# A change to a kernel

A Trainium2 kernel in Tile. Each change is traced through the code before it is run; then its result is given, and at the end why.

## The inputs

From the reference program:

~~~python
D_MODEL = 1024
BATCH = 1
SEQ = 2048
DEPTH = 1
CHUNK = 128
MIX_WIDTH = D_MODEL
GMLP_WIDTH = MIX_WIDTH // 2
GMLP_GROUP_DIM = 128
N_GMLP_GROUPS = GMLP_WIDTH // GMLP_GROUP_DIM
RET_WIDTH = MIX_WIDTH - GMLP_WIDTH
RET_HEAD_DIM = 128
N_RET_HEADS = RET_WIDTH // RET_HEAD_DIM
ROPE_THETA = 10000.0
EPS = 1e-6
PROJ_SIZES = [GMLP_WIDTH, GMLP_WIDTH, GMLP_WIDTH, RET_WIDTH, RET_WIDTH, RET_WIDTH, RET_WIDTH]
PROJ_WIDTH = sum(PROJ_SIZES)
PROJ_SPLITS = [int(i) for i in np.cumsum(PROJ_SIZES)[:-1]]
kernel_name = "hybrid_gmlp_retention_adaln_block"
_first_inputs = setup_inputs
_narrow_inputs = setup_inputs
_drawn_inputs = setup_inputs
def setup_inputs(seed: int = 0) -> dict:
    key = jax.random.key(seed)
    ks = jax.random.split(key, 14)
    f32 = jnp.float32
    x = jax.random.normal(ks[0], (BATCH, SEQ, D_MODEL), f32)
    c = jax.random.normal(ks[1], (BATCH, D_MODEL), f32)
    positions = jnp.broadcast_to(jnp.arange(SEQ, dtype=jnp.int32)[None, :], (BATCH, SEQ))
    w_ada = jax.random.normal(ks[2], (DEPTH, D_MODEL, 3 * D_MODEL), f32) * (0.5 * D_MODEL ** -0.5)
    b_ada = jax.random.normal(ks[3], (DEPTH, 3 * D_MODEL), f32) * 0.02
    g_pre = 1.0 + 0.02 * jax.random.normal(ks[4], (DEPTH, D_MODEL), f32)
    w_in = jax.random.normal(ks[5], (DEPTH, D_MODEL, PROJ_WIDTH), f32) * (D_MODEL ** -0.5)
    gmlp_ln_g = 1.0 + 0.02 * jax.random.normal(ks[6], (DEPTH, GMLP_WIDTH), f32)
    gmlp_ws = jax.random.normal(ks[7], (DEPTH, N_GMLP_GROUPS, CHUNK, CHUNK), f32) * (CHUNK ** -0.5)
    gmlp_bs = 1.0 + 0.02 * jax.random.normal(ks[8], (DEPTH, N_GMLP_GROUPS, CHUNK), f32)
    ret_gn_g = 1.0 + 0.02 * jax.random.normal(ks[9], (DEPTH, RET_WIDTH), f32)
    w_out = jax.random.normal(ks[10], (DEPTH, MIX_WIDTH, D_MODEL), f32) * (MIX_WIDTH ** -0.5)
    g_post = 1.0 + 0.02 * jax.random.normal(ks[11], (DEPTH, D_MODEL), f32)
    return {"x": x, "c": c, "positions": positions, "w_ada": w_ada, "b_ada": b_ada,
            "g_pre": g_pre, "w_in": w_in, "gmlp_ln_g": gmlp_ln_g, "gmlp_ws": gmlp_ws,
            "gmlp_bs": gmlp_bs, "ret_gn_g": ret_gn_g, "w_out": w_out, "g_post": g_post}
def setup_inputs(seed=0):
    import zlib
    import numpy as np
    out = dict(_first_inputs(seed))
    spreads = {}
    factors = {'g_pre': 5.906, 'gmlp_ln_g': 8.0, 'gmlp_bs': 8.0, 'ret_gn_g': 8.0, 'g_post': 8.0}
    for name, (base, spread) in spreads.items():
        noise = np.random.default_rng([zlib.crc32(name.encode()), seed]).standard_normal(out[name].shape)
        drawn = base * np.exp(spread * noise) if base else spread * noise
        out[name] = __import__('jax').numpy.asarray(drawn.astype(out[name].dtype))
    for name, factor in factors.items():
        out[name] = (out[name] * factor).astype(out[name].dtype)
    return out
def setup_inputs(seed=0):
    out = dict(_narrow_inputs(seed))
    wider = {'gmlp_ln_g': 6.14, 'gmlp_bs': 4.86, 'ret_gn_g': 12.0, 'g_post': 3.34}
    for name, times in wider.items():
        mean = out[name].mean()
        out[name] = (mean + times * (out[name] - mean)).astype(out[name].dtype)
    return out
def setup_inputs(seed=0):
    import zlib
    import numpy as np
    out = dict(_drawn_inputs(seed))
    spreads = {}
    factors = {}
    for name, (base, spread) in spreads.items():
        noise = np.random.default_rng([zlib.crc32(name.encode()), seed]).standard_normal(out[name].shape)
        drawn = base * np.exp(spread * noise) if base else spread * noise
        out[name] = __import__('jax').numpy.asarray(drawn.astype(out[name].dtype))
    for name, factor in factors.items():
        out[name] = (out[name] * factor).astype(out[name].dtype)
    return out
~~~

## The kernel

This version passes the check below. Parts that the changes do not touch are left out, as marked.

~~~python
import math
from contextlib import ExitStack
import numpy as np
import concourse.bass as bass
import concourse.tile as tile
from concourse import mybir
from concourse._compat import with_exitstack
F32 = mybir.dt.float32
F32R = mybir.dt.float32r
BF16 = mybir.dt.bfloat16
I32 = mybir.dt.int32
AF = mybir.ActivationFunctionType
ALU = mybir.AluOpType
PSUM = bass.MemoryType.PSUM
ORDERED = {mybir.EngineType.PE, mybir.EngineType.DVE, mybir.EngineType.Activation,
           mybir.EngineType.Pool}
P = 128
D = 1024
SEQ = 2048
KB = D // P
HEADS = 4
GROUPS = 4
HALF = SEQ // 2
NCH = HALF // P
QUAD = 4
QT = QUAD * P
XBUF = (9, 3)
# ... lines 28 to 33 stand in the diff
C3 = float(np.float32(2 * math.pi - C1 - float(np.float32(2 * math.pi - C1))))
INV2PI = 1.0 / (2 * math.pi)
def _cut(v, step):
    hi = math.floor(v / step) * step
    return hi, v - hi
def _wrapped(v):
    from fractions import Fraction
    two_pi = Fraction(314159265358979323846264338327950288419716939937510, 10 ** 50) * 2 \
        / Fraction(1)
    n = round(Fraction(v) / two_pi)
# ... lines 44 to 46 left out
class Slots:
# ... lines 48 to 50 left out
    def at(self, delay, fn):
        self.due.setdefault(self.now + delay, []).append(fn)
    def tick(self):
        self.now += 1
        for fn in self.due.pop(self.now - 1, []):
            fn()
    def flush(self):
        while self.due:
            self.tick()
@with_exitstack
def tile_hybrid_layer(ctx: ExitStack, tc, x, xt, wm, wg, win, wout, wst, cols, rows, pos, cst, invf,
                      out):
    nc = tc.nc
    V, S, G, T, SP = nc.vector, nc.scalar, nc.gpsimd, nc.tensor, nc.sync
    const = ctx.enter_context(tc.tile_pool(name="const", bufs=1))
    hpool = ctx.enter_context(tc.tile_pool(name="hpool", bufs=1))
    wpool = ctx.enter_context(tc.tile_pool(name="wpool", bufs=16))
    k2 = ctx.enter_context(tc.tile_pool(name="k2", bufs=9))
    small = ctx.enter_context(tc.tile_pool(name="small", bufs=3))
    ps_m = ctx.enter_context(tc.tile_pool(name="ps_m", bufs=4, space=PSUM))
    ps_s = ctx.enter_context(tc.tile_pool(name="ps_s", bufs=4, space=PSUM))
    slots = Slots()
    ctx.enter_context(tc.manual_schedule(engines=ORDERED))
    cols_t = const.tile([P, 36], F32, name="cols_t")
    SP.dma_start(cols_t, cols)
    cst_t = const.tile([P, 264], F32, name="cst_t")
# ... lines 77 to 84 stand in the diff
    S.activation(sc, cols_t[:, 0:8], AF.Silu)
    b1 = const.tile([P, KB], F32, name="b1")
    V.tensor_scalar(b1, cols_t[:, 16:24], 1.0, None, ALU.add)
    ss2 = const.tile([P, 2, NCH], F32, name="ss2")
    rs2 = const.tile([P, NCH], F32, name="rs2")
    a_col = const.tile([P, KB], F32, name="a_col")
    s_col = const.tile([P, KB], F32, name="s_col")
    wst_t = const.tile([P, GROUPS, P], F32, name="wst_t")
    bs_b = const.tile([P, GROUPS, P], F32, name="bs_b")
    gn_b = const.tile([P, HEADS, P], F32, name="gn_b")
    gg = const.tile([P, D], F32, name="gg")
    posf = const.tile([P, SEQ // P], F32, name="posf")
    invf_b = const.tile([P, 64], F32, name="invf_b")
    cos_t = const.tile([P, NCH, 64], F32, name="cos_t")
    sin_t = const.tile([P, NCH, 2, 64], F32, name="sin_t")
    raw, blocks = {}, {}
# ... lines 101 to 107 left out
    def wdma(i):
        if i >= 2 * PER_HALF or i in raw or i in blocks:
            return
        raw[i] = wpool.tile([P, 512], F32, name=f"wr{i}", tag="wr", bufs=4)
        SP.dma_start(raw[i], wsrc(i))
    def wsplit(i, eng=V, gap=1):
        wdma(i)
        r = raw.pop(i)
        hi = wpool.tile([P, 512], F32R, name=f"wh{i}", tag="wh")
        lo = wpool.tile([P, 512], F32R, name=f"wl{i}", tag="wl")
        blocks[i] = (hi, lo)
        S.copy(hi, r)
        def rest():
            eng.tensor_tensor(lo, r, hi.bitcast(F32), ALU.subtract)
        if gap:
            slots.at(gap - 1, rest)
        else:
            rest()
    def mm3(ps, l, r, first, last):
        T.matmul(ps, l[0], r[0], start=first, stop=False)
        T.matmul(ps, l[0], r[1], start=False, stop=False)
        T.matmul(ps, l[1], r[0], start=False, stop=last)
    worder = [i + KB * j for i in range(KB) for j in range(2)] + list(range(2 * KB, 2 * PER_HALF))
    done = [0]
    def pump(eng=V, gap=1, ahead=3):
        if done[0] < len(worder):
            wsplit(worder[done[0]], eng, gap)
            done[0] += 1
# ... lines 136 to 148 stand in the diff
        G.tensor_tensor(rs, rs, nhalf[:, 0:n], ALU.pow)
    def xdiag(rs):
# ... lines 151 to 157 stand in the diff
        SP.dma_start(xx, x[row:row + P, hf * 512:(hf + 1) * 512])
        jk = k2.tile([P, 512], BF16, name="xj", tag="k2")
        S.activation(jk, xx, AF.Square, scale=1.0 / 32.0, accum_out=ss2[:, hf, ch:ch + 1])
    def xfull():
# ... lines 162 to 174 stand in the diff
        SP.dma_start(t, xt[half * 2 + q, kb])
        return t
    def hnew(half, q, kb):
        hi = hpool.tile([P, QT], F32R, name=f"hh{half}{q}{kb}", tag=f"hh{q}{kb}")
# ... lines 179 to 185 stand in the diff
            V.scalar_tensor_tensor(xk, xk, a, rb, ALU.mult, ALU.mult)
        else:
            G.tensor_tensor(xk, xk, rb, ALU.mult)
# ... lines 189 to 194 stand in the diff
        def rest():
            if on_v:
                V.scalar_tensor_tensor(lo, xk, b, hi.bitcast(F32), ALU.add, ALU.subtract)
            else:
                V.tensor_tensor(lo, xk, hi.bitcast(F32), ALU.subtract)
        slots.at(gaps[0] - 1, middle)
        slots.at(gaps[1] - 1, rest)
    def hchunk(half, ch, kb):
        hi, lo = hT[half, ch // QUAD, kb]
        c = slice((ch % QUAD) * P, (ch % QUAD + 1) * P)
        return hi[:, c], lo[:, c]
    def tables(half):
        todo = []
        def t(name):
            return k2.tile([P, NCH, 64], F32, name=name, tag="k2")
        ang, m1, lo, m0 = (t(n) for n in ("ang", "m1", "lo", "m0"))
        nn, r = cos_t, sin_t[:, :, 0, :]
        pb = posf[:, half * NCH:(half + 1) * NCH].unsqueeze(2).broadcast_to([P, NCH, 64])
        fb = invf_b.unsqueeze(1).broadcast_to([P, NCH, 64])
        def rnd(dst, src, scale):
            todo.append(lambda: V.tensor_scalar(dst, src, scale, MAGIC, ALU.mult, ALU.add))
            todo.append(lambda: V.tensor_scalar(dst, dst, MAGIC, None, ALU.subtract))
        def axpy(dst, m, k, y):
            todo.append(lambda: V.scalar_tensor_tensor(dst, m, k, y, ALU.mult, ALU.add))
        todo.append(lambda: V.tensor_tensor(ang, pb, fb, ALU.mult))
        rnd(m1, ang, 2.0 ** -12)
        axpy(lo, m1, -(2.0 ** 12), ang)
# ... lines 222 to 224 left out
        rnd(nn, lo, INV2PI)
        axpy(r, nn, -C1, lo)
        axpy(r, nn, -C2, r)
        axpy(r, nn, -C3, r)
        t0 = lo
        todo.append(lambda: V.tensor_scalar(t0, m2, D21A, None, ALU.mult))
        axpy(t0, m0, D12A, t0)
        rnd(nn, t0, INV2PI)
        axpy(t0, nn, -C1, t0)
        todo.append(lambda: V.tensor_tensor(r, r, t0, ALU.add))
# ... lines 235 to 238 left out
        s1, c1 = m1, lo
        LIM = 3.1415925
        def wrap(dst, src):
            rnd(nn, src, INV2PI)
            axpy(dst, nn, -C1, src)
            axpy(dst, nn, -C2, dst)
            todo.append(lambda: V.tensor_scalar(dst, dst, LIM, -LIM, ALU.min, ALU.max))
        wrap(s1, r)
        todo.append(lambda: V.tensor_scalar(r, s1, math.pi / 2, None, ALU.add))
        wrap(c1, r)
        todo.append(lambda: S.activation(cos_t, c1, AF.Sin))
        todo.append(lambda: S.activation(sin_t[:, :, 1, :], s1, AF.Sin))
# ... lines 251 to 257 stand in the diff
        nb = small.tile([P, GROUPS], F32, name="nbv", bufs=4)
        box = {}
        def stats():
            for g in range(GROUPS):
                V.bn_stats(st[:, g, :], ps[:, g * P:(g + 1) * P])
            for g in range(GROUPS):
                V.bn_aggr(mv[:, g, :], st[:, g, :])
        def root():
            rsqrt_eps(rs, mv[:, :, 1], GROUPS)
        def norm():
            vh = box["vh"] = k2.tile([P, GROUPS, P], F32, name="vh", tag="k2")
            V.scalar_tensor_tensor(nb, mv[:, :, 0], -1.0, rs, ALU.mult, ALU.mult)
            for g in range(GROUPS):
                S.activation(vh[:, g, :], ps[:, g * P:(g + 1) * P], AF.Identity,
                             bias=nb[:, g:g + 1], scale=rs[:, g:g + 1])
        def mix():
            mx = box["mx"] = ps_s.tile([P, GROUPS, P], F32, name="mx", tag="sm")
            for g in range(GROUPS):
                T.matmul(mx[:, g, :], box["vh"][:, g, :], wst_t[:, g, :], start=True, stop=True)
        def into_y():
            y = yT[half, ch // QUAD]
            for g in range(GROUPS):
                V.scalar_tensor_tensor(y[:, ch % QUAD, g, :], box["mx"][:, g, :],
                                       cols_t[:, 32 + g:33 + g], bs_b[:, g, :], ALU.mult, ALU.add)
        for t, fn in zip(when, (stats, root, norm, mix, into_y)):
            slots.at(t, fn)
    def ug_small(half, q, g, pu, pg, when=(0, 1, 4)):
        us = k2.tile([P, QUAD, P], F32, name="us", tag="k2")
        def gate():
            S.activation(us, pg.rearrange("p (c t) -> p c t", c=QUAD), AF.Silu)
        def both():
            V.tensor_tensor(us, us, pu.rearrange("p (c t) -> p c t", c=QUAD), ALU.mult)
        def into_y():
            y = yT[half, q][:, :, g, :]
            G.tensor_tensor(y, y, us, ALU.mult)
        for t, fn in zip(when, (gate, both, into_y)):
            slots.at(t, fn)
    state = {}
    yq = {}
    def ret_small(pool, half, h, ch, ps):
        A = pool.tile([P, 4, 64], F32, name="rA", tag="rA", bufs=2)
# ... lines 299 to 307 left out
        final = half == 1 and ch == NCH - 1
# ... lines 309 to 318 left out
        rs = small.tile([P, 1], F32, name="grs")
        box = {}
# ... lines 321 to 330 left out
        def turn():
            tp = box["tp"] = ps_s.tile([P, 512], F32, name="tp", tag="sm")
            T.transpose(tp[:, 0:P], rot[:, 0:P], ident)
            T.transpose(tp[:, P:2 * P], rot[:, P:2 * P], ident)
            if not final:
                kv = box["kv"] = ps_s.tile([P, 512], F32, name="kv", tag="sm")
                T.matmul(kv[:, 0:P], rot[:, P:2 * P], vp, start=True, stop=True)
# ... lines 338 to 347 left out
        def score():
            sp = box["sp"] = ps_s.tile([P, 512], F32, name="scp", tag="sm")
            T.matmul(sp[:, 0:P], qkT[:, 1, :], qkT[:, 0, :], start=True, stop=True)
        def causal():
            V.tensor_tensor(pr, box["sp"][:, 0:P], mask, ALU.mult)
# ... lines 353 to 371 left out
        def yturn():
            tp = box["ytp"] = ps_s.tile([P, QUAD, P], F32, name="ytp", tag="sm")
# ... lines 374 to 383 left out
    def ysplit(half, ch, part):
        y = yT[half, ch // QUAD][:, ch % QUAD, 4 * part:4 * part + 4, :]
        hi = k2.tile([P, 4, P], F32R, name="yh", tag="k2")
        lo = k2.tile([P, 4, P], F32R, name="yl", tag="k2")
        S.copy(hi, y)
        ys[ch, part] = (hi, lo)
        def rest():
            V.tensor_tensor(lo, y, hi.bitcast(F32), ALU.subtract)
        slots.at(0, rest)
    def out_tail(pool, half, ch, z, xr):
        row = half * HALF + ch * P
        ss = small.tile([P, 2], F32, name="zss")
        rs = small.tile([P, 1], F32, name="zrs")
        def square(c):
            jk = pool.tile([P, 512], BF16, name="jz", tag="zo", bufs=2)
# ... lines 399 to 402 left out
        def result(c):
            cs = slice(c * 512, (c + 1) * 512)
            zo = pool.tile([P, 512], F32, name="zo", tag="zo", bufs=2)
            V.scalar_tensor_tensor(zo, z[c], rs, gg[:, cs], ALU.mult, ALU.mult)
            V.tensor_tensor(xr[:, cs], xr[:, cs], zo, ALU.add)
            SP.dma_start(out[row:row + P, cs], xr[:, cs])
        slots.at(0, lambda: square(0))
        slots.at(0, lambda: square(1))
        slots.at(2, root)
        slots.at(4, lambda: result(0))
        slots.at(6, lambda: result(1))
    def v_unit(half, ch):
        ps = ps_m.tile([P, 512], F32, name="pv", tag="m")
        for kb in range(KB):
            slots.tick()
            if half == 1 and kb == 1:
                pump()
            mm3(ps, hchunk(half, ch, kb), blocks[half * PER_HALF + kb], kb == 0, kb == KB - 1)
        v_small(half, ch, ps)
    def ug_cols(w, ug, pr):
        cs = slice((2 * ug + pr) * P, (2 * ug + pr + 1) * P)
        return w[0][:, cs], w[1][:, cs]
    def ug_pair(half, pp, q, pr, pumps=1, other=None):
        blk = half * PER_HALF + (1 + pp) * KB
        pus = []
        for ug in range(2):
            if other and ug == 0:
                pu = other.tile([P, QT], F32, name="pug", tag="sm")
            else:
                pu = ps_m.tile([P, QT], F32, name="pug", tag="m")
            for kb in range(KB):
                slots.tick()
                if kb in (2, 5)[:pumps]:
                    pump()
                mm3(pu, ug_cols(blocks[blk + kb], ug, pr), hT[half, q, kb], kb == 0, kb == KB - 1)
            pus.append(pu)
        ug_small(half, q, 2 * pp + pr, *pus)
    def start(sp):
        def slab_load(kb):
            sl = []
            for hf in range(2):
                t = sp.tile([P, 4, 256], F32, name="slab", tag="x", bufs=XBUF[0])
# ... lines 445 to 451 stand in the diff
                return sc[:, kc:kc + 1]
            def scaled():
                acp = sp.tile([P, 256], F32, name="acp", tag="acp", bufs=2)
                for n, kc in enumerate(on_act):
                    if n == 0:
                        S.activation(acp, sl[kc], AF.Copy, scale=s1(kc))
                        continue
                    tmp = sp.tile([P, 256], F32, name="acq", tag="acq", bufs=2)
                    S.activation(tmp, sl[kc], AF.Copy, scale=s1(kc))
                    G.tensor_tensor(acp, acp, tmp, ALU.add)
                return acp
            def chain(part):
                for kc in part:
                    if kc == on_v[0]:
                        V.tensor_scalar(acc, sl[kc], s1(kc), None, ALU.mult)
# ... lines 467 to 475 stand in the diff
            for i in range(2):
                wdma(worder[2 * n + i])
        pv = [ps_m.tile([P, 512], F32, name=f"pv0{c}", tag="m") for c in range(QUAD)]
        pu, pg, tp, md = (ps_s.tile([P, 512], F32, name=n, tag="sm") for n in ("pu0", "pg0", "tp0",
                                                                              "md"))
# ... lines 481 to 487 stand in the diff
                T.transpose(tp[:, c * P:(c + 1) * P], xs[c][:, kb * P:(kb + 1) * P], ident)
            xk[kb] = k2.tile([P, QT], F32, name="xk", tag="k2")
# ... lines 490 to 529 stand in the diff
            f, e = kb == 0, kb == KB - 1
            if kb + 3 < KB:
                slabs[kb + 3] = slab_load(kb + 3)
                for i in range(2):
                    wdma(worder[2 * (kb + 3) + i])
# ... lines 535 to 588 stand in the diff
        pos_i = mp.tile([P, SEQ // P], I32, name="pos_i", tag="pos")
        SP.dma_start(pos_i, pos)
        slots.at(6, lambda: V.tensor_copy(posf, pos_i))
        SP.dma_start(gn_b, rows[0:1, 512:1024].rearrange("o (g t) -> o g t", g=4)
                     .partition_broadcast(P))
        SP.dma_start(gg, rows[0:1, 1024:2048].partition_broadcast(P))
        accg = mp.tile([P, D], F32, name="accg", tag="accg")
        def part(kc, c):
            a, s1 = accg[:, c * 512:(c + 1) * 512], sc[:, kc:kc + 1]
            w = mp.tile([P, 512], F32, name="wgt", tag="wgt", bufs=3)
            SP.dma_start(w, wg[kc, :, c * 512:(c + 1) * 512])
            if kc == 0:
# ... lines 601 to 611 stand in the diff
            for c in range(2):
# ... lines 613 to 628 stand in the diff
            if kb % 3 == 0 and (ch - 4) * 3 + kb // 3 < KB:
                hb["x", (ch - 4) * 3 + kb // 3] = xdma(1, 0, (ch - 4) * 3 + kb // 3)
            if kb % 3 == 2 or (kb == 7 and ch < 6):
                k = (ch - 4) * 3 + (kb // 3 if kb % 3 == 2 else 2)
                if k < KB:
                    hbuild(1, 0, k, hb["x", k], hb[0], True, (1, 2))
    def ret_pass(rp, half, hd):
        blk = half * PER_HALF + (3 + hd) * KB
        for ch in range(NCH):
            last = hd == HEADS - 1 and ch == NCH - 1
            ps = ps_m.tile([P, 512], F32, name="pr_", tag="m")
            for kb in range(KB):
                slots.tick()
                if kb == 5 or (last and kb in (1, 3, 7)):
                    pump()
# ... lines 644 to 646 left out
                    early_quad(ch, kb)
                if last and kb in (3, 6):
                    ysplit(half, 0, kb // 3 - 1)
                mm3(ps, hchunk(half, ch, kb), blocks[blk + kb], kb == 0, kb == KB - 1)
            ret_small(rp, half, hd, ch, ps)
    ys = {}
    def z_mms(z, l, r, f, e):
        T.matmul(z, l[0], r[0], start=f, stop=False)
        T.matmul(z, l[0], r[1], start=False, stop=False)
        T.matmul(z, l[1], r[0], start=False, stop=e)
# ... lines 657 to 666 stand in the diff
                ysplit(half, ch + 1, n // 12)
            hi, lo = ys[ch, kb // 4]
            l = hi[:, kb % 4, :], lo[:, kb % 4, :]
            z_mms(z[c], l, blocks[ob + 2 * kb + c], kb == 0, kb == KB - 1)
            if (half == 0 and ch == NCH - 1 and n % 2 == 1) or (ch == 0 and n in (0, 1, 3, 5, 7)):
                pump()
        if ch == 0:
            op = close()
        xr = op.tile([P, D], F32, name="xr", tag="x", bufs=2)
# ... lines 676 to 695 stand in the diff
            for pr in range(2):
                ug_pair(0, 0, 1, pr, 2)
        else:
            for ch in range(NCH):
                v_unit(1, ch)
            for q in range(2):
                for pr in range(2):
                    ug_pair(1, 0, q, pr)
        for n, fn in enumerate(tables(half)):
            slots.at(min(2 * n, 60) + 2, fn)
# ... lines 706 to 710 left out
        rp_cm = tc.tile_pool(name=f"ret{half}", bufs=1, reuse_waits="tile")
        rp = rp_cm.__enter__()
        for hd in range(HEADS):
            ret_pass(rp, half, hd)
            if half == 0 and hd == 1:
                xfull()
        def close():
            rp_cm.__exit__(None, None, None)
            cms.append(tc.tile_pool(name=f"out{half}", bufs=1, reuse_waits="tile"))
            return cms[-1].__enter__()
        cms, op = [], None
        for ch in range(NCH):
            op = out_unit(op, half, ch, close)
# ... lines 724 to 730 stand in the diff
                    slots.at(10, row)
                if 1 <= ch <= 6:
                    for i, kb in enumerate(range(ch - 1, ch if ch < 6 else KB)):
                        def fetch(kb=kb):
                            hb["x", kb] = xdma(1, 1, kb)
                        def build(kb=kb):
                            hbuild(1, 1, kb, hb["x", kb], hb[1], False, (4, 6))
                        slots.at(4 * i, fetch)
                        slots.at(4 * i + 4, build)
        if half == 0:
            slots.at(10, lambda cm=cms[-1]: cm.__exit__(None, None, None))
        else:
            cms[-1].__exit__(None, None, None)
def kernel(**inputs):
# ... lines 745 to 749 left out
    x = f("x").reshape(SEQ, D)
    w_ada, b_ada = f("w_ada")[0], f("b_ada")[0]
    w_in, w_out = f("w_in")[0], f("w_out")[0]
    xt = x.T.reshape(KB, P, 4, QT).transpose(2, 0, 1, 3)
# ... lines 754 to 756 left out
    wg = wa[:, :, 2].reshape(KB, P, D)
# ... lines 758 to 766 left out
    wst = f("gmlp_ws")[0].transpose(2, 0, 1)
    def col(a, n):
        return a.reshape(n, P).T
    cols = np.concatenate([col(f("c")[0], KB), col(b_ada[0:D], KB), col(b_ada[D:2 * D], KB),
                           col(f("g_pre")[0], KB), col(f("gmlp_ln_g")[0], GROUPS)], axis=1)
    rows = np.concatenate([f("gmlp_bs")[0].reshape(-1), f("ret_gn_g")[0], b_ada[2 * D:],
# ... lines 773 to 778 left out
    mask = (i[:, None] <= i[None, :]).astype(np.float64)
# ... lines 780 to 795 left out
~~~

## The check

Each version is built for the chip and then run in the instruction-level simulator with its race detector on. The run must end, and the outputs must be finite and agree with the reference within bounds. A version can fail by a data race, a semaphore race, a deadlock, NaN or inf, wrong values, a read of memory that it has not written, or a refusal by the build. The simulator fills memory that was never written with NaN and refuses most reads of bytes that still belong to an earlier tile. Tile gives a tile its slot at its first write; tiles of one tag take their slots in the order in which the code first writes them, while other ready work may be reordered; a deadlock over slots is found when the kernel is built.

## Change 1, to the kernel above

~~~diff
--- before.py
+++ after.py
@@ -28,6 +28,7 @@
 R_WHEN = (0, 1, 3, 4, 6, 7, 8, 9, 10, 12, 13)
 EPS = 1e-6
 MAGIC = 12582912.0
+NORM, MIX, ROW, BLD, STAT, UGB = (1,2,4,6),4,2,3,(0,0,1,2),2
 GAMMA = [1.0 - 2.0 ** (-5.0 - h) for h in range(HEADS)]
 C1 = 6.28125
 C2 = float(np.float32(2 * math.pi - C1))
@@ -77,8 +78,9 @@
     SP.dma_start(cst_t, cst)
     ident, mask = cst_t[:, 0:P], cst_t[:, P:2 * P]
     kdec, epsd = cst_t[:, 256:260], cst_t[:, 260:264]
-    ones = const.tile([P, P], F32, name="ones")
-    G.memset(ones, 1.0)
+    ones_r = const.tile([P, P], F32R, name="ones")
+    ones = ones_r.bitcast(F32)
+    G.memset(ones_r, 1.0)
     nhalf = const.tile([P, 4], F32, name="nhalf")
     G.memset(nhalf, -0.5)
     sc = const.tile([P, KB], F32, name="sc")
@@ -136,13 +138,15 @@
         for i in worder[done[0]:done[0] + ahead]:
             wdma(i)
     hT = {}
-    def xload(pool, half, q, t):
+    def xload(pool, half, q, t, parts=1):
         row = half * HALF + q * QT + t * P
         xx = pool.tile([P, D], F32, name=f"xs{half}{q}{t}", tag="x", bufs=XBUF[half])
-        SP.dma_start(xx, x[row:row + P, :])
+        for n in range(parts):
+            cs = slice(n * D // parts, (n + 1) * D // parts)
+            SP.dma_start(xx[:, cs], x[row:row + P, cs])
         return xx
-    def xmean(pool, xx, ss):
-        jk = k2.tile([P, D], BF16, name="jk", tag="k2")
+    def xmean(xx, ss):
+        jk = k2.tile([P, xx.shape[-1]], BF16, name="jk", tag="k2")
         S.activation(jk, xx, AF.Square, scale=1.0 / 32.0, accum_out=ss)
     def rsqrt_eps(rs, ms, n=1):
         G.tensor_scalar(rs, ms, 1.0, EPS, ALU.mult, ALU.add)
@@ -151,7 +155,17 @@
         dg = k2.tile([P, QUAD, P], F32, name="dg", tag="k2")
         for t in range(QUAD):
             V.tensor_scalar(dg[:, t, :], ident, rs[:, t:t + 1], None, ALU.mult)
-        return dg
+        return [(ones, dg)]
+    def xdiag2(rs):
+        hi = small.tile([P, QUAD], F32R, name="rsh")
+        lo = small.tile([P, QUAD], F32, name="rsl")
+        V.tensor_copy(hi, rs)
+        V.tensor_tensor(lo, rs, hi.bitcast(F32), ALU.subtract)
+        dg = [k2.tile([P, QUAD, P], F32R, name="dgr", tag="k2") for _ in range(2)]
+        for t in range(QUAD):
+            V.tensor_scalar(dg[0][:, t, :], ident, hi.bitcast(F32)[:, t:t + 1], None, ALU.mult)
+            V.tensor_scalar(dg[1][:, t, :], ident, lo[:, t:t + 1], None, ALU.mult)
+        return [(ones_r, d) for d in dg]
     def xpart(half, ch, hf):
         row = half * HALF + ch * P
         xx = k2.tile([P, 512], F32, name="xp", tag="k2")
@@ -162,13 +176,17 @@
         G.tensor_tensor(rs2, ss2[:, 0, :], ss2[:, 1, :], ALU.add)
         for q in range(2):
             rsqrt_eps(rs2[:, q * QUAD:(q + 1) * QUAD], rs2[:, q * QUAD:(q + 1) * QUAD], QUAD)
-    def xrow(dg):
+    def xrow(dg, eng=None):
         rb_ps = ps_s.tile([P, QUAD, P], F32, name="rb_ps", tag="sm")
-        T.matmul(rb_ps, ones, dg, start=True, stop=True)
+        for n, (l, d) in enumerate(dg):
+            T.matmul(rb_ps, l, d, start=n == 0, stop=n == len(dg) - 1)
         rb = k2.tile([P, QT], F32, name="rb", tag="k2")
         def rest():
             V.tensor_copy(rb, rb_ps.rearrange("p c t -> p (c t)"))
-        slots.at(0, rest)
+        if eng is S:
+            S.copy(rb, rb_ps.rearrange("p c t -> p (c t)"))
+        else:
+            slots.at(0, rest)
         return rb
     def xdma(half, q, kb):
         t = k2.tile([P, QT], F32, name=f"xt{half}{q}{kb}", tag="k2")
@@ -179,7 +197,7 @@
         lo = hpool.tile([P, QT], F32R, name=f"hl{half}{q}{kb}", tag=f"hl{q}{kb}")
         hT[half, q, kb] = (hi, lo)
         return hi, lo
-    def hbuild(half, q, kb, xk, rb, on_v=False, gaps=(2, 3)):
+    def hbuild(half, q, kb, xk, rb, on_v=False, gaps=(2, 3), on_s=False):
         hi, lo = hnew(half, q, kb)
         a, b = a_col[:, kb:kb + 1], s_col[:, kb:kb + 1]
         if on_v:
@@ -189,6 +207,9 @@
         def middle():
             if on_v:
                 S.activation(hi, xk, AF.Identity, bias=b)
+            elif on_s:
+                S.activation(hi, xk, AF.Identity, bias=b, scale=a)
+                S.activation(xk, xk, AF.Identity, bias=b, scale=a)
             else:
                 V.tensor_scalar(xk, xk, a, b, ALU.mult, ALU.add)
                 S.copy(hi, xk)
@@ -251,7 +272,7 @@
         todo.append(lambda: V.tensor_scalar(sin_t[:, :, 0, :], sin_t[:, :, 1, :], -1.0, None, ALU.mult))
         return todo
     yT = {}
-    def v_small(half, ch, ps, when=(0, 2, 4, 7, 9)):
+    def v_small(half, ch, ps, when=(0, 2, 4, 8, 10)):
         mv = small.tile([P, GROUPS, 2], F32, name="mv", bufs=4)
         st = small.tile([P, GROUPS, 6], F32, name="st")
         rs = small.tile([P, GROUPS], F32, name="rsv", bufs=4)
@@ -445,7 +466,7 @@
                 SP.dma_start(t, wm[kb, :, 4 * hf:4 * hf + 4, :])
                 sl += [t[:, k, :] for k in range(4)]
             return sl
-        def slab_sum(sl, on_act=(0, 1, 4), on_pe=()):
+        def slab_sum(sl, on_act=(0, 1), on_pe=()):
             acc = sp.tile([P, 256], F32, name="acc", tag="acc", bufs=3)
             on_v = [k for k in range(KB) if k not in on_act + on_pe]
             def s1(kc):
@@ -467,9 +488,10 @@
                     else:
                         V.scalar_tensor_tensor(acc, sl[kc], s1(kc), acc, ALU.mult, ALU.add)
             return acc, scaled, chain, on_v, [(sl[kc], s1(kc)) for kc in on_pe]
-        xs = [xload(sp, 0, 0, t) for t in range(QUAD)]
         slabs = {0: slab_load(0)}
+        xs = [xload(sp, 0, 0, 0)]
         wdma(worder[0])
+        xs += [xload(sp, 0, 0, t, 1 + t // 3) for t in range(1, QUAD)]
         wdma(worder[1])
         for n in (1, 2):
             slabs[n] = slab_load(n)
@@ -481,7 +503,7 @@
         xk, xn = {}, {}
         def xsums(tiles, ss, rs, ts):
             for t in ts:
-                xmean(sp, tiles[t], ss[:, t:t + 1])
+                xmean(tiles[t], ss[:, t:t + 1])
                 rsqrt_eps(rs[:, t:t + 1], ss[:, t:t + 1])
         def turn(kb):
             for c in range(QUAD):
@@ -490,40 +512,102 @@
             S.copy(xk[kb], tp)
         def mod(kb, acc, direct):
             terms = direct + [(acc, ones[:, 0:1])]
-            for c in range(2):
-                o, cs = md[:, 2 * kb + c:2 * kb + c + 1], slice(c * P, (c + 1) * P)
-                for n, (l, r) in enumerate(terms):
-                    T.matmul(o, l[:, cs], r, start=n == 0, stop=n == len(terms) - 1)
-            a, b = a_col[:, kb:kb + 1], s_col[:, kb:kb + 1]
-            V.tensor_scalar(a, md[:, 2 * kb:2 * kb + 1], b1[:, kb:kb + 1],
-                            cols_t[:, 24 + kb:25 + kb], ALU.add, ALU.mult)
-            V.tensor_scalar(b, md[:, 2 * kb + 1:2 * kb + 2], cols_t[:, 8 + kb:9 + kb], None, ALU.add)
-            hi, lo = hnew(0, 0, kb)
-            S.activation(hi, xk[kb], AF.Identity, bias=b, scale=a)
+            o = [md[:, 2 * kb:2 * kb + 1], pu[:, 0:1] if kb == 0 else md[:, 2 * kb + 1:2 * kb + 2]]
+            steps = [(n, c) for c in range(2) for n in range(len(terms))]
+            if kb == 0:
+                steps = [(n, c) for n in range(len(terms)) for c in range(2)]
+            for n, c in steps:
+                T.matmul(o[c], terms[n][0][:, c * P:(c + 1) * P], terms[n][1], start=n == 0,
+                         stop=n == len(terms) - 1)
+            V.tensor_scalar(a_col[:, kb:kb + 1], o[0], b1[:, kb:kb + 1], cols_t[:, 24 + kb:25 + kb],
+                            ALU.add, ALU.mult)
+            V.tensor_scalar(s_col[:, kb:kb + 1], o[1], cols_t[:, 8 + kb:9 + kb], None, ALU.add)
+        def h_high(kb, src, hi):
+            S.activation(hi, src, AF.Identity, bias=s_col[:, kb:kb + 1], scale=a_col[:, kb:kb + 1])
+        def h_low(kb, parts, eng=V):
+            hi, lo = hT[0, 0, kb]
             t = k2.tile([P, QT], F32, name="t2", tag="k2")
-            V.tensor_scalar(t, xk[kb], a, b, ALU.mult, ALU.add)
+            for cs, src in parts:
+                if eng is S:
+                    h_high(kb, src, t[:, cs])
+                    continue
+                V.tensor_scalar(t[:, cs], src, a_col[:, kb:kb + 1], s_col[:, kb:kb + 1], ALU.mult,
+                                ALU.add)
             return lambda: V.tensor_tensor(lo, t, hi.bitcast(F32), ALU.subtract)
-        ss = small.tile([P, QUAD], F32, name="ss")
-        rs = small.tile([P, QUAD], F32, name="rs")
-        acc, _, chain, on_v, direct = slab_sum(slabs[0], (), (0, 1, 4))
-        for t in range(QUAD):
-            xsums(xs, ss, rs, [t])
-            if t == QUAD - 1:
-                chain(on_v[:2])
-            V.tensor_scalar(xs[t], xs[t], rs[:, t:t + 1], None, ALU.mult)
-        chain(on_v[2:])
-        turn(0)
-        pump(V, 0, 0)
-        pump(G, 0, 0)
-        low = mod(0, acc, direct)
-        def next_sum(kb):
-            acc, scaled, chain, on_v, direct = slab_sum(slabs[kb])
-            acp = scaled()
+        def next_products(kb):
+            acc, products, chain, on_v, direct = slab_sum(slabs[kb])
+            return acc, products(), chain, on_v, direct
+        def next_sum(kb, low, part=None):
+            acc, acp, chain, on_v, direct = part or next_products(kb)
             chain(on_v)
             V.tensor_tensor(acc, acc, acp, ALU.add)
+            low()
             return acc, direct
-        nxt = next_sum(1)
+        acc, _, chain, on_v, direct = slab_sum(slabs[0], (), (0, 1, 2))
+        chain(on_v)
+        ss = small.tile([P, QUAD + 1], F32, name="ss")
+        rs = small.tile([P, QUAD], F32, name="rs")
+        hi0 = hnew(0, 0, 0)[0]
+        def t0(c):
+            return (tp, pg)[c % 2][:, c // 2 * P:(c // 2 + 1) * P]
+        def turn0(c):
+            T.transpose(t0(c), xs[c][:, 0:P], ident)
+        def high0(c):
+            h_high(0, t0(c), hi0[:, c * P:(c + 1) * P])
+        def mms0(c):
+            l, w = hchunk(0, c, 0), blocks[0]
+            T.matmul(pv[c], l[0], w[0], start=True, stop=False)
+            T.matmul(pv[c], l[0], w[1], start=False, stop=False)
+        def scaled(t, a, b):
+            V.tensor_scalar(xs[t][:, a:b], xs[t][:, a:b], rs[:, t:t + 1], None, ALU.mult)
+        def stat(t):
+            xmean(xs[t], ss[:, t:t + 1])
+            rsqrt_eps(rs[:, t:t + 1], ss[:, t:t + 1])
+        stat(0)
+        pump(G, 0, 0)
+        mod(0, acc, direct)
+        scaled(0, 0, P)
+        scaled(0, P, D)
+        turn0(0)
+        stat(1)
+        high0(0)
+        stat(2)
+        scaled(1, 0, P)
+        scaled(1, P, D)
+        turn0(1)
+        mms0(0)
+        high0(1)
+        xmean(xs[3][:, 0:512], ss[:, 3:4])
+        scaled(2, 0, P)
+        scaled(2, P, D)
+        turn0(2)
+        mms0(1)
+        xmean(xs[3][:, 512:D], ss[:, 4:5])
+        G.tensor_tensor(ss[:, 3:4], ss[:, 3:4], ss[:, 4:5], ALU.add)
+        rsqrt_eps(rs[:, 3:4], ss[:, 3:4])
+        high0(2)
+        pump(G, 0, 0)
+        acc, products, chain, on_v, direct = slab_sum(slabs[1], (0, 1, 4))
+        chain(on_v[:1])
+        scaled(3, 0, P)
+        chain(on_v[1:2])
+        scaled(3, P, 2 * P)
+        turn0(3)
+        mms0(2)
+        high0(3)
+        mms0(3)
+        low = h_low(0, [(slice(c * P, (c + 1) * P), t0(c)) for c in (0, 2, 1, 3)])
+        acp = products()
         low()
+        chain(on_v[2:])
+        V.tensor_tensor(acc, acc, acp, ALU.add)
+        scaled(3, 2 * P, D)
+        nxt = acc, direct
+        def ug_high(kb):
+            for p, ug in zip((pu, pg), range(2)):
+                u = ug_cols(blocks[KB + kb], ug, 0)
+                T.matmul(p, u[0], hT[0, 0, kb][0], start=kb == 0, stop=False)
+                T.matmul(p, u[1], hT[0, 0, kb][0], start=False, stop=False)
         ss1 = small.tile([P, QUAD], F32, name="ss")
         rs1 = small.tile([P, QUAD], F32, name="rs")
         for kb in range(KB):
@@ -535,54 +619,64 @@
             w, hk = blocks[kb], hT[0, 0, kb]
             ugw = [ug_cols(blocks[KB + kb], ug, 0) for ug in range(2)]
             for c in range(QUAD):
-                l = hchunk(0, c, kb)
-                T.matmul(pv[c], l[0], w[0], start=f, stop=False)
-                T.matmul(pv[c], l[0], w[1], start=False, stop=False)
+                if not f:
+                    l = hchunk(0, c, kb)
+                    T.matmul(pv[c], l[0], w[0], start=False, stop=False)
+                    T.matmul(pv[c], l[0], w[1], start=False, stop=False)
                 if c == 1 and not e:
+                    if kb == KB - 2:
+                        xsums(xn, ss1, rs1, range(1))
                     turn(kb + 1)
                     pump(G, 0, 0)
                     pump(G, 0, 0)
+            part = None
+            if f:
+                ug_high(kb)
+                part = next_products(2)
             if not e:
-                low = mod(kb + 1, *nxt)
+                mod(kb + 1, *nxt)
+                h_high(kb + 1, xk[kb + 1], hnew(0, 0, kb + 1)[0])
+                low = h_low(kb + 1, [(slice(0, QT), xk[kb + 1])], S)
                 if kb + 2 < KB:
-                    nxt = next_sum(kb + 2)
-                low()
+                    nxt = next_sum(kb + 2, low, part)
+                else:
+                    low()
             if kb == KB - 3:
                 xn = [xload(sp, 0, 1, t) for t in range(QUAD)]
+                SP.dma_start(wst_t, wst)
+                SP.dma_start(bs_b, rows[0:1, 0:512].rearrange("o (g t) -> o g t", g=4)
+                             .partition_broadcast(P))
+            if kb == KB - 2:
+                G.tensor_tensor(wst_t, wst_t, mask.unsqueeze(1).broadcast_to([P, GROUPS, P]), ALU.mult)
+                xsums(xn, ss1, rs1, range(1, 3))
             if e:
-                xsums(xn, ss1, rs1, range(2))
-            for p, u in zip((pu, pg), ugw):
-                T.matmul(p, u[0], hk[0], start=f, stop=False)
-                T.matmul(p, u[1], hk[0], start=False, stop=False)
+                xsums(xn, ss1, rs1, range(3, QUAD))
+            if not f:
+                ug_high(kb)
             for c in range(QUAD):
                 T.matmul(pv[c], hchunk(0, c, kb)[1], w[0], start=False, stop=e)
             for p, u in zip((pu, pg), ugw):
                 T.matmul(p, u[0], hk[1], start=False, stop=e)
-        SP.dma_start(wst_t, wst)
-        SP.dma_start(bs_b, rows[0:1, 0:512].rearrange("o (g t) -> o g t", g=4).partition_broadcast(P))
-        xsums(xn, ss1, rs1, range(2, QUAD))
-        for c in range(QUAD):
-            v_small(0, c, pv[c], (0, 0, 1 + c, 4 + 2 * c, 6 + 2 * c))
-        ug_small(0, 0, 0, pu, pg, (0, 1, 15))
-        return rs1
-    def second_quad(rs1):
+        return pv, pu, pg, rs1
+    def second_quad(pv, pu, pg, rs1):
         xk = [xdma(0, 1, kb) for kb in range(2)]
         box = {}
         def diag():
             box["dg"] = xdiag(rs1)
         def row():
-            box["rb"] = xrow(box["dg"])
-        def masked():
-            V.tensor_tensor(wst_t, wst_t, mask.unsqueeze(1).broadcast_to([P, GROUPS, P]), ALU.mult)
+            box["rb"] = xrow(box["dg"], S)
         def build(kb):
-            hbuild(0, 1, kb, xk[kb], box["rb"], kb % 2 == 1)
+            hbuild(0, 1, kb, xk[kb], box["rb"], kb % 2 == 1, (2, 3), True)
             if kb + 2 < KB:
                 xk.append(xdma(0, 1, kb + 2))
-        slots.at(0, diag)
-        slots.at(1, masked)
-        slots.at(2, row)
+        for c in range(QUAD):
+            v_small(0, c, pv[c], (STAT[c], STAT[c], NORM[c], MIX + 2 * c, MIX + 2 + 2 * c))
+            if c == 0:
+                slots.at(0, diag)
+        ug_small(0, 0, 0, pu, pg, (0, UGB, 15))
+        slots.at(ROW, row)
         for kb in range(KB):
-            slots.at(5 + kb + kb // 2, lambda kb=kb: build(kb))
+            slots.at(BLD + kb + kb // 2, lambda kb=kb: build(kb))
         ug_pair(0, 0, 0, 1, 0, ps_s)
     def gate_and_tables(mp):
         SP.dma_start(invf_b, invf.partition_broadcast(P))
@@ -601,11 +695,19 @@
                 V.tensor_scalar(a, w, s1, None, ALU.mult)
             else:
                 V.scalar_tensor_tensor(a, w, s1, a, ALU.mult, ALU.add)
+        def halves():
+            for c in range(2):
+                a = accg[:, c * 512:(c + 1) * 512]
+                hi, lo = mp.tile([P, 512], F32R, name="ah", tag="wgt", bufs=3), a.bitcast(F32R)
+                ag[c] = hi, lo
+                S.copy(hi, a)
+                V.tensor_tensor(lo, a, hi.bitcast(F32), ALU.subtract)
         def spread():
             for c in range(2):
                 cs = slice(c * 512, (c + 1) * 512)
                 gps[c] = ps_s.tile([P, 512], F32, name="gps", tag="sm")
-                T.matmul(gps[c], ones, accg[:, cs], start=True, stop=True)
+                T.matmul(gps[c], ones_r, ag[c][0], start=True, stop=False)
+                T.matmul(gps[c], ones_r, ag[c][1], start=False, stop=True)
                 gp[c] = mp.tile([P, 512], F32, name="gp", tag="wgt", bufs=3)
                 SP.dma_start(gp[c], rows[0:1, 2048 + c * 512:2560 + c * 512].partition_broadcast(P))
         def end():
@@ -613,16 +715,17 @@
                 cs = slice(c * 512, (c + 1) * 512)
                 V.tensor_tensor(gg[:, cs], gps[c], gg[:, cs], ALU.add)
                 V.tensor_tensor(gg[:, cs], gg[:, cs], gp[c], ALU.mult)
-        gps, gp = {}, {}
+        gps, gp, ag = {}, {}, {}
         for kc in range(KB):
             for c in range(2):
                 slots.at(6 * kc + 3 * c + 8, lambda kc=kc, c=c: part(kc, c))
+        slots.at(61, halves)
         slots.at(64, spread)
         slots.at(67, end)
     hb = {}
     def early_quad(ch, kb):
         if ch == 3 and kb == 0:
-            hb["dg"] = xdiag(rs2[:, 0:QUAD])
+            hb["dg"] = xdiag2(rs2[:, 0:QUAD])
         if ch == 3 and kb == 3:
             hb[0] = xrow(hb["dg"])
         if 4 <= ch <= 6:
@@ -657,10 +760,10 @@
     def out_unit(op, half, ch, close):
         ob = half * PER_HALF + 7 * KB
         final = half == 1 and ch == NCH - 1
-        z = [ps_m.tile([P, 512], F32, name=f"z{c}", tag="m") for c in range(2)]
+        z = [ps_m.tile([P, 512], F32, name=f"z{c}", tag="m") for c in range(2 + final)]
         steps = [(kb, c) for kb in range(KB) for c in range(2)]
         if final:
-            steps = [(kb, c) for c in range(2) for kb in range(KB)]
+            return out_last(op, ob, ch, z)
         for n, (kb, c) in enumerate(steps):
             slots.tick()
             if n in (9, 12) and ch + 1 < NCH:
@@ -676,20 +779,49 @@
         row = half * HALF + ch * P
         SP.dma_start(xr, x[row:row + P, :])
         out_tail(op, half, ch, z, xr)
-        if final:
-            slots.flush()
+        return op
+    def out_last(op, ob, ch, z):
+        row = HALF + ch * P
+        xr = op.tile([P, D], F32, name="xr", tag="x", bufs=2)
+        SP.dma_start(xr, x[row:row + P, :])
+        zg = k2.tile([P, 512], F32, name="zg", tag="k2"), k2.tile([P, 512], F32, name="zg", tag="k2")
+        ss = small.tile([P, 3], F32, name="zs3")
+        rs = small.tile([P, 1], F32, name="zrs")
+        parts = [(0, 0, 512), (1, 0, 256), (1, 256, 512)]
+        for n, (c, a, b) in enumerate(parts):
+            zz = z[n][:, 0:b - a]
+            for kb in range(KB):
+                slots.tick()
+                hi, lo = ys[ch, kb // 4]
+                w = blocks[ob + 2 * kb + c]
+                z_mms(zz, (hi[:, kb % 4, :], lo[:, kb % 4, :]), (w[0][:, a:b], w[1][:, a:b]), kb == 0,
+                      kb == KB - 1)
+            def gained(n=n, zz=zz, c=c, a=a, b=b):
+                jk = k2.tile([P, 512], BF16, name="jk", tag="k2")
+                S.activation(jk[:, a:b], zz, AF.Square, scale=1.0 / 32.0, accum_out=ss[:, n:n + 1])
+                V.tensor_tensor(zg[c][:, a:b], zz, gg[:, c * 512 + a:c * 512 + b], ALU.mult)
+                if n == 1:
+                    G.tensor_scalar(rs, ss[:, 0:1], ss[:, 1:2], EPS, ALU.add, ALU.add)
+            slots.at(0, gained)
+        slots.flush()
+        G.tensor_tensor(rs, rs, ss[:, 2:3], ALU.add)
+        G.tensor_tensor(rs, rs, nhalf[:, 0:1], ALU.pow)
+        for c in range(2):
+            cs = slice(c * 512, (c + 1) * 512)
+            V.scalar_tensor_tensor(xr[:, cs], zg[c], rs, xr[:, cs], ALU.mult, ALU.add)
+            SP.dma_start(out[row:row + P, cs], xr[:, cs])
         return op
     for half in range(2):
         if half == 0:
             with tc.tile_pool(name="start", bufs=1, reuse_waits="tile") as sp:
-                rs1 = start(sp)
+                first = start(sp)
             ypool = ctx.enter_context(tc.tile_pool(name="ypool", bufs=2, reuse_waits="tile"))
         for q in range(2):
             yT[half, q] = ypool.tile([P, QUAD, KB, P], F32, name=f"yT{half}{q}", tag="yT")
         if half == 0:
             mid_cm = tc.tile_pool(name="mid", bufs=1, reuse_waits="tile")
             mp = mid_cm.__enter__()
-            second_quad(rs1)
+            second_quad(*first)
             for ch in range(QUAD, NCH):
                 v_unit(0, ch)
             gate_and_tables(mp)
@@ -724,7 +856,7 @@
             if half == 0:
                 if ch == 0:
                     def diag():
-                        hb["dg"] = xdiag(rs2[:, QUAD:2 * QUAD])
+                        hb["dg"] = xdiag2(rs2[:, QUAD:2 * QUAD])
                     def row():
                         hb[1] = xrow(hb["dg"])
                     slots.at(8, diag)
~~~

### Trace

1. Diff, in order.
- New constants NORM, MIX, ROW, BLD, STAT, UGB.
- `ones_r` is an F32R tile and `ones` its F32 view.
- `xload` may split its DMA. `xmean` takes any width.
- `xdiag` returns a list. `xdiag2` makes two `k2` tiles plus `rsh` and `rsl`.
- `xrow` accumulates over the list and may copy out on ACT. `hbuild` gains `on_s`.
- `v_small` has later mix and into_y.
- `start`: load order, `mod` with one column in `pu`, a hand-ordered first block using `tp`/`pg`, `h_high`/`h_low`, moved `wst_t`/`bs_b` loads.
- `second_quad` takes over the four `v_small` calls.
- `halves` splits `accg` into F32R. `early_quad` and the `diag` of the output phase use `xdiag2`.
- `out_last` uses three `ps_m` tiles and `zg`, `zs3`.

2. Who writes `ones_r` first? `G.memset(ones_r, 1.0)`, before every read. The F32 readers see 1.0 through the bitcast, and 1.0 has no low mantissa bits to lose. The F32R matmuls pair it with F32R data written as F32R. Whether the builder dislikes an F32R memset, the Trainium skill does not say; no printed line shows a refusal.

3. Load slots in `start`, tag "x", 9 slots: s0a s0b x0 x1 x2 x3 s1a s1b s2a, then s2b waits for a slab 0 tile. Slab 0 is read by `chain(on_v)` with kc 3..7 and by `mod(0)` with kc 0..2, neither needing s2b. Tag "wr", 4 slots: raws 0, 8, 1, 9; raw 2 waits for `pump` of raw 0 and raw 10 for raw 8. Both pumps are emitted before anything reads slab 2. At kb=5 the four xs are held, `next_sum(7)` has been emitted, so five slots serve the four `xn`. No cycle.

4. `mod(0)` interleaves two groups: do they clear each other? `o[0]` is md[:, 0:1], `o[1]` is pu[:, 0:1], separate tiles in separate banks. The Trainium skill's PSUM page has the first matmul clear bits only in its own bank. For kb=1..7 both columns lie in md, but the steps run c outer, so each group ends before the next starts, and finished data stays. `pu` restarts in `ug_high(0)`, after `s_col` was read in program order, and that pair is tracked as a dependency.

5. First block. t0: c=0 tp[0:128], c=1 pg[0:128], c=2 tp[128:256], c=3 pg[128:256]. Each `turn0(c)` follows `scaled(c, 0, P)`, which follows rs[c]. `high0(c)` precedes `mms0(c)` in all four cases, and `blocks[0]` is made by the first pump. For xs[3], ss columns 3 and 4 are both written, added, then rooted before `scaled(3, 0, P)`. `turn(1)` at kb=0 reads columns 128..255: `scaled(3, P, 2 * P)` is earlier. Columns 256 on come before `nxt` and before `turn(2)`. `h_low(0)` reads tp and pg before `turn(1)` and `ug_high(0)` overwrite them. All four chunks of t are written before `low()`.

6. Are pv and ug groups started once? pv[c] starts in `mms0`; in the loop `if not f` skips kb=0, and the lo products follow with start=False. pu/pg start at kb=0 in `ug_high(0)`, and for later kb `if not f: ug_high(kb)`. Last: `stop=e` at kb=7. Each product is done once.

7. Partial sums. Slab 1 with (0,1,4): on_v = 2,3,5,6,7, chained [:1], [1:2], [2:], the first initialising acc. Slab 2 uses `part` from `next_products(2)` at kb=0: acp is kc 0 and 1, chain 2..7. All eight terms are present. acc has 3 slots, acp 2, and at most two of each are live.

8. `second_quad`, k2 with 9 slots. T0 is the first tick; an `at(n)` inside a tick fires n+1 later. Builds run at 3,4,6,7,9,10,12,13. xk0 lives start..6, xk1 start..7, xk2 3..9, xk3 4..10, xk4 from 6, xk5 from 7. vh: 1..4, 2..6, 4..8, 6..10; us 0..15; rb 2..13; dg 0..2.
- T4: mix(0) was registered before norm(2), so vh0 ends first; after build(1) us, rb, xk0-3, vh1, vh2 = 8.
- T6: mix(1), then norm(3), then build(2): us, rb, xk0-3, vh2, vh3, xk4 = 9.
- T7: xk0 has gone; xk5 makes 9 again.
- T9: us, rb, xk2-5, vh3, xk6 = 8.
Never ten, and every slot needed was freed by instructions already emitted.

9. PSUM there. ps_s: the first pug at T0, rb_ps at T2, mx at 4,6,8,10, with pg freed at T0 and pu at T2, where `both` is registered before `row`. That fits in four. The second pug on ps_m appears at T8; pv[0] was read by norm at T1. stats/root precede norm for every c: (0,1), (0,2), (1,4), (2,6). rb is written at T2 and first read at T3. `into_y` writes run at 6,8,10,12, before the G multiply at 15. `wst_t` is loaded at kb=5 and masked at kb=6, before mix at T4; bs_b also.

10. `hbuild` with on_s: G forms xk*rb, ACT writes hi from a*xk+b, then rewrites xk in place, V subtracts. hi was taken before the overwrite on the same ordered queue, and Tile supplies the semaphore. Right values.

11. Gate: last `part` at 6*7+3+8 = 53, `halves` 61, `spread` 64. Tag "wgt" with 3 slots: hi0, hi1, gp0, then gp1 takes hi0's slot, whose matmul is already emitted. The in-place lo overwrites accg, no longer needed as F32. hi+lo restores the sum.

12. `xdiag2` in the output phase: `diag` fires at n=8 of ch=1. ys[1,0] is done after n=7, so ys[1,1] 2 + dgr 2 = 4; n=9 gives 6; after the row matmul, rb; n=12 gives 7. Fits. The early_quad call adds one tile between kb=0 and 3; the other holders there are partly left out.

13. `out_last`: z[0] at tick 0 while chunk 6 holds two banks; z[1] at tick 8, after result(1) at slot 6. k2: ys 4 + zg 2 + jk 1 = 7. xr has 2 slots; chunk 5's was finished during chunk 6. rs = ss0+ss1+EPS, then +ss2, then pow -0.5; `flush()` emits gained(2) first. Output zg*rs+xr with zg = z*gg equals the earlier form. Default arguments fix n, zz, c, a, b. Columns 0..511, 512..767 and 768..1023 are all covered.

14. Weighing: slot lifetimes, bank sharing, first writes and arithmetic all close. The riskiest new access is xk4 and xk5 taking the ninth k2 slot at T6 and T7; it closes by mix(1) being emitted before norm(3) and `build(2)`. The residue is an unseen builder rule about F32R and the omitted k2 users in the retention pass. The forecast is a pass.

Verdict before the run: it passes the check (chance of passing: 83 in 100).

### Result

The version was refused by the build.

~~~text
AssertionError: memset: ap has dtype dt.float32r, which MEMSET cannot write (the compiler back end fails NEFF generation with NCC_IXCG864, an ISA check); memset a float32 bitcast of the access pattern instead, ap.bitcast(dt.float32), which fills it with the constant's float32 bits (a float32r matmul truncates the low 12 mantissa bits of whatever the tile holds)
  line 925, in kernel: tile_hybrid_layer(tc, *args)
  line 83, in tile_hybrid_layer: G.memset(ones_r, 1.0)
~~~

## Trying a fix

The message says that `MEMSET` cannot write an access pattern of dtype float32r, and its line 83 is `G.memset(ones_r, 1.0)`. The change made `ones_r` an F32R tile, with `ones` as its F32 view, and pointed the memset at the F32R name; before the change it wrote a plain F32 tile. Step 2 of the trace raised this question and left it open. A repair that keeps the memset has to write the same bytes through a float32 access pattern, with the F32R view kept for the matmuls of `xdiag2` and `spread`. `ones` is already that bitcast, so writing it is enough. The constant 1.0 has zero in its low 12 mantissa bits, so truncation alters nothing. The only other printed memset, on `nhalf`, writes F32.

~~~diff
--- before.py
+++ after.py
@@ -81,5 +81,5 @@
     ones_r = const.tile([P, P], F32R, name="ones")
     ones = ones_r.bitcast(F32)
-    G.memset(ones_r, 1.0)
+    G.memset(ones, 1.0)
     nhalf = const.tile([P, 4], F32, name="nhalf")
     G.memset(nhalf, -0.5)
~~~

The memset now has the float32 form that the message asks for, on the same tile and engine, before every reader. Slots, lifetimes and values stay as traced, and the F32R matmuls still read exact ones. The risk is a second fault that the early refusal hid: a slot cycle among the `k2` tiles, some of whose users are left out, or another builder rule. The traced counts close, so a pass is likelier. Chance of passing: 82 in 100.

The patched version was refused by the build.

~~~text
DOES NOT COMPILE: [INTERNAL_ERROR] [NCC_INLA001] Unhandled exception with message: === BIR verification failed ===
Reason: Instruction output is consumed by FP32r matmult I-1532 but is not rounded to FP32r
Instruction: I-1207
Opcode: TensorScalarPtr
Instruction Source: (TensorScalarPtr: I-1207)Source Kernel "kernel:"File "kernel.py",line 695
Output index: 0
Argument AP:
Access Pattern: [[1024,128],[1,512]]
Offset: 0
Memory Location: {accg_1129}@SB<0,215136>(128x4096)#Internal DebugInfo: <accg_1129||[128, 1024]>
[cut]
~~~

### A second try, on top of the first

The run shows the first fault gone: the memset passes, and a fault it hid now shows. The message says that FP32r matmul I-1532 consumes an output not rounded to FP32r, written by I-1207 at line 695 into `accg_1129`; the rest is cut. Line 695 is `V.tensor_scalar(a, w, s1, None, ALU.mult)` with an F32 view of `accg`. The change's `halves` made `lo` the view `a.bitcast(F32R)` of that tile, and `spread` feeds it to a matmul, so the F32 sums count as its producers too. `lo` needs a tile written only as F32R. Holding hi and lo of both columns would take four of the three "wgt" slots, so each column is split and multiplied before the next. No other printed line bitcasts to F32R.

~~~diff
--- before.py
+++ after.py
@@ -696,19 +696,17 @@
             else:
                 V.scalar_tensor_tensor(a, w, s1, a, ALU.mult, ALU.add)
-        def halves():
-            for c in range(2):
-                a = accg[:, c * 512:(c + 1) * 512]
-                hi, lo = mp.tile([P, 512], F32R, name="ah", tag="wgt", bufs=3), a.bitcast(F32R)
-                ag[c] = hi, lo
-                S.copy(hi, a)
-                V.tensor_tensor(lo, a, hi.bitcast(F32), ALU.subtract)
-        def spread():
-            for c in range(2):
-                cs = slice(c * 512, (c + 1) * 512)
-                gps[c] = ps_s.tile([P, 512], F32, name="gps", tag="sm")
-                T.matmul(gps[c], ones_r, ag[c][0], start=True, stop=False)
-                T.matmul(gps[c], ones_r, ag[c][1], start=False, stop=True)
-                gp[c] = mp.tile([P, 512], F32, name="gp", tag="wgt", bufs=3)
-                SP.dma_start(gp[c], rows[0:1, 2048 + c * 512:2560 + c * 512].partition_broadcast(P))
+        def halves(c):
+            a = accg[:, c * 512:(c + 1) * 512]
+            hi = mp.tile([P, 512], F32R, name="ah", tag="wgt", bufs=3)
+            lo = mp.tile([P, 512], F32R, name="al", tag="wgt", bufs=3)
+            ag[c] = hi, lo
+            S.copy(hi, a)
+            V.tensor_tensor(lo, a, hi.bitcast(F32), ALU.subtract)
+        def spread(c):
+            gps[c] = ps_s.tile([P, 512], F32, name="gps", tag="sm")
+            T.matmul(gps[c], ones_r, ag[c][0], start=True, stop=False)
+            T.matmul(gps[c], ones_r, ag[c][1], start=False, stop=True)
+            gp[c] = mp.tile([P, 512], F32, name="gp", tag="wgt", bufs=3)
+            SP.dma_start(gp[c], rows[0:1, 2048 + c * 512:2560 + c * 512].partition_broadcast(P))
         def end():
             for c in range(2):
@@ -720,6 +718,8 @@
             for c in range(2):
                 slots.at(6 * kc + 3 * c + 8, lambda kc=kc, c=c: part(kc, c))
-        slots.at(61, halves)
-        slots.at(64, spread)
+        slots.at(61, lambda: halves(0))
+        slots.at(64, lambda: spread(0))
+        slots.at(64, lambda: halves(1))
+        slots.at(66, lambda: spread(1))
         slots.at(67, end)
     hb = {}
~~~

Both operands of the `spread` matmuls that come from `accg` are now tiles whose only writer gives F32R. The three "wgt" slots carry hi0, lo0 and gp0, then hi1 and lo1 after the first pair of matmuls, then gp1 after the second, so no cycle arises and no space is added. `end` at 67 still comes last. What remains is whether the rounding rule accepts the float32 memset of `ones`, and slot counts in left-out lines. Chance of passing: 80 in 100.

The patched version passed the check.

The run confirms that the float32 memset of `ones` and the separate F32R `lo` build together and pass; the patched version was not run on a chip. For the check, the patch cures both faults. It gives up the in-place `lo` and the joint split at 61: column 1 is now split at 64 and multiplied at 66. No run tested that timing alone.

## Why change 1 failed

Two rules decide the case, and both come from the build's messages: a MEMSET may not write a float32r access pattern, and a computation (a memset apart) that writes into a tile which a float32r matmul consumes must round its output to FP32r, even where a later write through the float32r view covers it. Before the change, `ones` and `accg` were F32 tiles and `spread` multiplied them as F32, so neither rule applied to them. The float32 memset of `ones` passes although `ones_r` feeds float32r matmuls.

On a chip. The build refuses this version, so no program exists and nothing reaches a chip.

The trace in hindsight. Step 2 quoted the very memset and asked who writes the tile first and whether 1.0 survives. It then closed on "no printed line shows a refusal", which takes the absence of a rule as permission. The diff marked the place: it turned an F32 memset destination into an F32R one, while `nhalf` kept F32.

Step 2 also said that the F32R matmuls use "F32R data written as F32R". Step 11 saw that the in-place `lo` overwrites `accg`, but asked only whether the F32 sum was still needed, and not who else had written the tile. The F32 writes of `part` were the second fault.

Step 14 ranked `xk4` and `xk5` in the `k2` pool as the riskiest access and left F32R as a residue; the retyped tiles deserved first place. The slot count of step 8 recounts correctly: 8, 9, 9, 8.

To carry over. When a change retypes a tile to float32r or views it so, check every instruction that writes it: this build refuses a `memset` through a float32r access pattern, even for 1.0, and refuses a float32r matmul on a tile into which an earlier computation wrote plain F32, even if a later write through the float32r view covers it.
